# Placing the weight-slice refills on ScalarE and VectorE in the last job of each projection stage

A Trainium2 kernel in raw Bass, reviewed for correctness before it was run.

## The reference

~~~python
import math
import jax
import jax.numpy as jnp
from jax import lax
import numpy as np
D_MODEL = 1024
BATCH = 1
SEQ = 1024
DEPTH = 1
HEAD_DIM = 64
A_GROUPS = ((128, 1), (512, 4), (2048, 16))
A_HEADS = 4
A_QKV_COLS = len(A_GROUPS) * 3 * A_HEADS * HEAD_DIM
A_OUT = A_HEADS * HEAD_DIM
B_Q_HEADS = 8
B_KV_HEADS = 2
B_GROUP = B_Q_HEADS // B_KV_HEADS
B_WINDOW = 128
B_Q_COLS = B_Q_HEADS * HEAD_DIM
B_KV_COLS = B_KV_HEADS * HEAD_DIM
M_HEADS = 4
M_HEAD_DIM = 128
M_Q_COLS = M_HEADS * M_HEAD_DIM
MEM_LEN = 256
IN_SPLITS = (A_QKV_COLS,
             A_QKV_COLS + B_Q_COLS,
             A_QKV_COLS + B_Q_COLS + B_KV_COLS,
             A_QKV_COLS + B_Q_COLS + 2 * B_KV_COLS)
IN_COLS = IN_SPLITS[-1] + M_Q_COLS
N_BRANCH = 3
D_FF = 2816
CONV_WIDTH = 3
ROPE_THETA = 500000.0
ROPE_DIM_FRAC = 4
BLOCK = 128
EPS = 1e-6
kernel_name = 'hybrid_dilated_swa_memory_convffn'
def rmsnorm(t, gain):
    tf = t.astype(jnp.float32)
    y = tf * lax.rsqrt(jnp.mean(tf * tf, axis=-1, keepdims=True) + EPS)
    return (y * gain.astype(jnp.float32)).astype(t.dtype)
def rope_partial(t, positions):
    dh = t.shape[-1]
    rot = dh // ROPE_DIM_FRAC
    half = rot // 2
    freqs = jnp.exp(jnp.arange(half, dtype=jnp.float32) * (-2.0 * math.log(ROPE_THETA) / rot))
    ang = positions.astype(jnp.float32)[:, :, None, None] * freqs
    cos, sin = jnp.cos(ang), jnp.sin(ang)
    t1 = t[..., :half].astype(jnp.float32)
    t2 = t[..., half:rot].astype(jnp.float32)
    rotated = jnp.concatenate([t1 * cos - t2 * sin, t2 * cos + t1 * sin], axis=-1).astype(t.dtype)
    return jnp.concatenate([rotated, t[..., rot:]], axis=-1)
def banded_attn(q, k, v, max_dist, sink=None):
    assert max_dist <= BLOCK
    n, hk, g, L, dh = q.shape
    nb = -(-L // BLOCK)
    pad = nb * BLOCK - L
    q = jnp.pad(q, ((0, 0), (0, 0), (0, 0), (0, pad), (0, 0))).reshape(n, hk, g, nb, BLOCK, dh)
    k = jnp.pad(k, ((0, 0), (0, 0), (0, pad), (0, 0))).reshape(n, hk, nb, BLOCK, dh)
    v = jnp.pad(v, ((0, 0), (0, 0), (0, pad), (0, 0))).reshape(n, hk, nb, BLOCK, dh)
    def with_prev(t):
        prev = jnp.pad(t, ((0, 0), (0, 0), (1, 0), (0, 0), (0, 0)))[:, :, :-1]
        return jnp.concatenate([prev, t], axis=3)
    kw, vw = with_prev(k), with_prev(v)
    s = jnp.einsum('nhgbqd,nhbkd->nhgbqk', q, kw).astype(jnp.float32) * (dh ** -0.5)
    qi = jnp.arange(BLOCK)[:, None]
    kj = jnp.arange(2 * BLOCK)[None, :]
    dist = qi + BLOCK - kj
    band = (dist >= 0) & (dist <= max_dist)
    blk = jnp.arange(nb)[:, None, None]
    mask = band[None] & ((blk > 0) | (kj[None] >= BLOCK))
    s = jnp.where(mask, s, -jnp.inf)
    lse = jax.nn.logsumexp(s, axis=-1)
    if sink is not None:
        lse = jnp.logaddexp(lse, sink.astype(jnp.float32)[None, :, :, None, None])
    p = jnp.exp(s - lse[..., None])
    o = jnp.einsum('nhgbqk,nhbkd->nhgbqd', p.astype(v.dtype), vw)
    o = o.reshape(n, hk, g, nb * BLOCK, dh)[:, :, :, :L]
    lse = lse.reshape(n, hk, g, nb * BLOCK)[:, :, :, :L]
    return o, lse
def to_residue(t, d):
    b, s, h, dh = t.shape
    return t.reshape(b, s // d, d, h, dh).transpose(0, 2, 3, 1, 4).reshape(b * d, h, s // d, dh)
def from_residue(t, d):
    nd, h, L = t.shape[:3]
    rest = t.shape[3:]
    t = t.reshape(nd // d, d, h, L, *rest)
    t = jnp.moveaxis(t, 3, 1)
    return t.reshape(nd // d, L * d, h, *rest)
def dilated_mixture_attn(qkv_a, positions, q_gain, k_gain):
    b, s = qkv_a.shape[:2]
    outs, lses = [], []
    for gi, (window, dil) in enumerate(A_GROUPS):
        q = rope_partial(rmsnorm(qkv_a[:, :, gi, 0], q_gain[gi]), positions)
        k = rope_partial(rmsnorm(qkv_a[:, :, gi, 1], k_gain[gi]), positions)
        v = qkv_a[:, :, gi, 2]
        o, lse = banded_attn(to_residue(q, dil)[:, :, None], to_residue(k, dil),
                             to_residue(v, dil), window // dil)
        outs.append(from_residue(o[:, :, 0], dil))
        lses.append(from_residue(lse[:, :, 0], dil))
    w = jax.nn.softmax(jnp.stack(lses), axis=0)
    o = jnp.einsum('gbshd,gbsh->bshd', jnp.stack(outs), w.astype(qkv_a.dtype))
    return o.reshape(b, s, A_OUT)
def sink_swa_gqa(q, k, v, positions, q_gain, k_gain, sinks):
    b, s = q.shape[:2]
    q = rope_partial(rmsnorm(q, q_gain), positions)
    k = rope_partial(rmsnorm(k, k_gain), positions)
    qg = q.reshape(b, s, B_KV_HEADS, B_GROUP, HEAD_DIM).transpose(0, 2, 3, 1, 4)
    o, _ = banded_attn(qg, k.transpose(0, 2, 1, 3), v.transpose(0, 2, 1, 3),
                       B_WINDOW - 1, sink=sinks.reshape(B_KV_HEADS, B_GROUP))
    return o.transpose(0, 3, 1, 2, 4).reshape(b, s, B_Q_COLS)
def memory_attn(mq, mem, mem_gain, w_kv, q_gain, k_gain):
    b, s = mq.shape[:2]
    m = mem.shape[1]
    kv = (rmsnorm(mem, mem_gain) @ w_kv).reshape(b, m, 2, M_HEADS, M_HEAD_DIM)
    mk = rmsnorm(kv[:, :, 0], k_gain)
    mv = kv[:, :, 1]
    q = rmsnorm(mq.reshape(b, s, M_HEADS, M_HEAD_DIM), q_gain)
    sc = jnp.einsum('bshd,bmhd->bhsm', q, mk).astype(jnp.float32) * (M_HEAD_DIM ** -0.5)
    p = jax.nn.softmax(sc, axis=-1)
    o = jnp.einsum('bhsm,bmhd->bshd', p.astype(mv.dtype), mv)
    return o.reshape(b, s, M_Q_COLS)
def conv_ffn(h, w_up, conv_w, conv_b, w_down):
    s = h.shape[1]
    u = h @ w_up
    up = jnp.pad(u, ((0, 0), (CONV_WIDTH - 1, 0), (0, 0)))
    c = conv_b
    for j in range(CONV_WIDTH):
        c = c + conv_w[j] * up[:, j:j + s]
    a, g = jnp.split(c, 2, axis=-1)
    return (jax.nn.silu(a) * g) @ w_down
def setup_inputs(seed: int = 0) -> dict:
    key = jax.random.key(seed)
    ks = jax.random.split(key, 32)
    f32 = jnp.float32
    L = DEPTH
    def w(k, shape, fan_in):
        return jax.random.normal(k, shape, f32) * (fan_in ** -0.5)
    def gain(k, shape):
        return 1.0 + 0.02 * jax.random.normal(k, shape, f32)
    positions = (jax.random.randint(ks[2], (BATCH, 1), 0, 1024, dtype=jnp.int32)
                 + jnp.arange(SEQ, dtype=jnp.int32)[None, :])
    return {
        'x': jax.random.normal(ks[0], (BATCH, SEQ, D_MODEL), f32),
        'mem': jax.random.normal(ks[1], (BATCH, MEM_LEN, D_MODEL), f32),
        'positions': positions,
        'attn_norm': gain(ks[3], (L, D_MODEL)),
        'w_in': w(ks[4], (L, D_MODEL, IN_COLS), D_MODEL),
        'a_q_norm': gain(ks[5], (L, len(A_GROUPS), HEAD_DIM)),
        'a_k_norm': gain(ks[6], (L, len(A_GROUPS), HEAD_DIM)),
        'b_q_norm': gain(ks[7], (L, HEAD_DIM)),
        'b_k_norm': gain(ks[8], (L, HEAD_DIM)),
        'b_sinks': jax.random.normal(ks[9], (L, B_Q_HEADS), f32),
        'mem_norm': gain(ks[10], (L, D_MODEL)),
        'w_mem_kv': w(ks[11], (L, D_MODEL, 2 * M_Q_COLS), D_MODEL),
        'm_q_norm': gain(ks[12], (L, M_HEAD_DIM)),
        'm_k_norm': gain(ks[13], (L, M_HEAD_DIM)),
        'w_o_a': w(ks[14], (L, A_OUT, D_MODEL), A_OUT),
        'w_o_b': w(ks[15], (L, B_Q_COLS, D_MODEL), B_Q_COLS),
        'w_o_m': w(ks[16], (L, M_Q_COLS, D_MODEL), M_Q_COLS),
        'w_gate': w(ks[17], (L, D_MODEL, N_BRANCH * D_MODEL), D_MODEL),
        'b_gate': 0.01 * jax.random.normal(ks[18], (L, N_BRANCH * D_MODEL), f32),
        'w_out': w(ks[19], (L, D_MODEL, D_MODEL), D_MODEL),
        'ffn_norm': gain(ks[20], (L, D_MODEL)),
        'w_up': w(ks[21], (L, D_MODEL, 2 * D_FF), D_MODEL),
        'conv_w': w(ks[22], (L, CONV_WIDTH, 2 * D_FF), CONV_WIDTH),
        'conv_b': 0.01 * jax.random.normal(ks[23], (L, 2 * D_FF), f32),
        'w_down': w(ks[24], (L, D_FF, D_MODEL), D_FF),
    }
def reference(x, mem, positions, attn_norm, w_in, a_q_norm, a_k_norm, b_q_norm, b_k_norm,
              b_sinks, mem_norm, w_mem_kv, m_q_norm, m_k_norm, w_o_a, w_o_b, w_o_m,
              w_gate, b_gate, w_out, ffn_norm, w_up, conv_w, conv_b, w_down):
    b, s, _ = x.shape
    for l in range(DEPTH):
        h = rmsnorm(x, attn_norm[l])
        proj = h @ w_in[l]
        qkv_a, b_q, b_k, b_v, m_q = jnp.split(proj, IN_SPLITS, axis=-1)
        qkv_a = qkv_a.reshape(b, s, len(A_GROUPS), 3, A_HEADS, HEAD_DIM)
        o_a = dilated_mixture_attn(qkv_a, positions, a_q_norm[l], a_k_norm[l])
        o_b = sink_swa_gqa(b_q.reshape(b, s, B_Q_HEADS, HEAD_DIM),
                           b_k.reshape(b, s, B_KV_HEADS, HEAD_DIM),
                           b_v.reshape(b, s, B_KV_HEADS, HEAD_DIM),
                           positions, b_q_norm[l], b_k_norm[l], b_sinks[l])
        o_m = memory_attn(m_q, mem, mem_norm[l], w_mem_kv[l], m_q_norm[l], m_k_norm[l])
        gates = jax.nn.sigmoid((h @ w_gate[l] + b_gate[l]).astype(jnp.float32))
        gates = gates.astype(x.dtype).reshape(b, s, N_BRANCH, D_MODEL)
        merged = (gates[:, :, 0] * (o_a @ w_o_a[l])
                  + gates[:, :, 1] * (o_b @ w_o_b[l])
                  + gates[:, :, 2] * (o_m @ w_o_m[l]))
        x = x + merged @ w_out[l]
        x = x + conv_ffn(rmsnorm(x, ffn_norm[l]), w_up[l], conv_w[l], conv_b[l], w_down[l])
    return x
_drawn_inputs = setup_inputs
def setup_inputs(seed=0):
    import zlib
    import numpy as np
    out = dict(_drawn_inputs(seed))
    spreads = {}
    factors = {'attn_norm': 8.0,
     'a_q_norm': 8.0,
     'a_k_norm': 8.0,
     'b_q_norm': 8.0,
     'b_k_norm': 8.0,
     'b_sinks': 55.203,
     'mem_norm': 8.0,
     'm_q_norm': 8.0,
     'm_k_norm': 8.0,
     'b_gate': 33.767,
     'ffn_norm': 10.677,
     'conv_b': 20.917}
    for name, (base, spread) in spreads.items():
        noise = np.random.default_rng([zlib.crc32(name.encode()), seed]).standard_normal(out[name].shape)
        drawn = base * np.exp(spread * noise) if base else spread * noise
        out[name] = jnp.asarray(drawn.astype(out[name].dtype))
    for name, factor in factors.items():
        out[name] = (out[name] * factor).astype(out[name].dtype)
    return out
~~~

## The kernel before

This version deadlocked:

~~~text
DeadlockException: Deadlock detected!
simulate(): machine quiescent with 42 timeline(s) still parked — deadlock:
  core 0 I-1998: parked on SemWait { wait: SyncWait { sync_type: semaphore, id: 139, ant_name: Some("w_used"), wait_mode: sem_ge_imm, wait_value: Some(42), wait_reg: None }, receive_overhead_ns: 8 }
  core 0 I-2000: parked on DeviceAcquire { device: Engine { engine: Activation, component: WAIT_STAGE }, role: OTHER, parts: DeviceParts { mask: 65535, mode: 0 } }
  core 0 I-2002: parked on DeviceAcquire { device: Engine { engine: Activation, component: WAIT_STAGE }, role: OTHER, parts: DeviceParts { mask: 65535, mode: 0 } }
  core 0 I-2004: parked on DeviceAcquire { device: Engine { engine: Activation, component: WAIT_STAGE }, role: OTHER, parts: DeviceParts { mask: 65535, mode: 0 } }
  core 0 I-2006: parked on DeviceAcquire { device: Engine { engine: Activation, component: WAIT_STAGE }, role: OTHER, parts: DeviceParts { mask: 65535, mode: 0 } }
  core 0 I-252: parked on SemWait { wait: SyncWait { sync_type: semaphore, id: 138, ant_name: Some("w_lo_dve"), wait_mode: sem_ge_imm, wait_value: Some(45), wait_reg: None }, receive_overhead_ns: 0 }
  core 0 I-3622: parked on SemWait { wait: SyncWait { sync_type: semaphore, id: 136, ant_name: Some("w_hi_done"), wait_mode: sem_ge_imm, wait_value: Some(50), wait_reg: None }, receive_overhead_ns: 7 }
[cut]
~~~

Parts that the change does not touch are left out, as marked.

~~~python
import math
from collections import namedtuple
from contextlib import ExitStack
import concourse.bass as bass
import numpy as np
from concourse import mybir
F32 = mybir.dt.float32
F32R = mybir.dt.float32r
I32 = mybir.dt.int32
ALU = mybir.AluOpType
ACT = mybir.ActivationFunctionType
AX = mybir.AxisListType
P = 128
EPS = 1e-6
MASKED = 1e30
START_MIN = 3e38
ROPE_THETA = 500000.0
ROT = 16
HALF = ROT // 2
STAGES = [
    ("A", 0, 0, 0, 512, 256, 8),
    ("memk", 0, 0, 0, 512, 0, 2),
# ... lines 23 to 28 left out
JOBS = [(s, t) for s, st in enumerate(STAGES) for t in range(st[6])]
KIND = [STAGES[s][0] for s, _ in JOBS]
NJ = len(JOBS)
UNITS_OF = {"memk": 0, "memv": 0, "A": 2, "B": 4, "M": 2}
UNITS = [(j, u) for j in range(NJ) for u in range(UNITS_OF[KIND[j]])]
NU = len(UNITS)
LAG = 2
X_GROUP = (0, 1, 2, 2, 3, 3, 4, 4, 5, 5)
X_TURNS = {(0, 2): ((1, 0), (1, 1)), (1, 0): ((2, 0), (2, 1)), (1, 3): ((3, 0), (3, 1))}
X_TURNS.update({(n - 2, 3 * h): ((n, h),) for n in range(4, 10) for h in range(2)})
RQ, RK = 3, 5
RP = 3
BATCHES = {"memk": 1, "memv": 0, "A": 1, "B": 2, "M": 1}
def count(kinds, upto):
    return sum(k in kinds for k in KIND[:max(upto, 0)])
QK_KINDS = ("memk", "A", "B", "M")
V_KINDS = ("memv", "A", "B")
HAS_Q = ("A", "B", "M")
HAS_K = ("memk", "A", "B")
# ... lines 48 to 53 left out
def whole(row):
    return 4 + 2 * row, 2
W0, W1 = (0, 2), (2, 2)
RAW_PLACES = ([W0, W1] + [half_of(r, h) for r in (6, 7, 8, 9) for h in range(2)] +
              [W0, W1] + [half_of(r, h) for r in (6, 7) for h in range(2)] +
              [whole(8), whole(9), W0, W1, whole(6), whole(7), W0, W1] +
              [whole(6), whole(7), W0, W1] * 4 +
              [W0, W1, whole(2), whole(4)] * 2)
def raw_place(n):
    return RAW_PLACES[n - 8]
def raw_group(n):
    if n < 8:
        return 2 + n
    first = raw_place(n)[0]
    return first // 2 if first < 4 else 2 + first - 16 if first >= 16 else 3 if first == 8 else 5
def raw_before(n):
    def pieces(m):
        return set(range(raw_place(m)[0], sum(raw_place(m)))) if m >= 8 else set()
    return next((m for m in range(n - 1, -1, -1) if raw_group(m) == raw_group(n) or pieces(m) & pieces(n)), None)
def raw_uses(n):
    return sum(raw_group(m) == raw_group(n) for m in range(n + 1))
def strided(j):
    return 0 <= j < NJ and STAGES[JOBS[j][0]][1] > 0
def gathers(upto):
    return sum(strided(j) for j in range(upto))
def has_prev(j):
    s, t = JOBS[j]
    kind, order = STAGES[s][:2]
    if kind == "M":
        return True
    return t > 0 if order == 0 else (t % 2 == 1 if order == 1 else False)
def step_slices(j):
    n = UNITS_OF[KIND[j - LAG]] if 0 <= j - LAG < NJ else 0
    if j >= LAG and n == 0 and 0 < UNITS_OF[KIND[j - LAG - 1]]:
        return [0, 2, 4]
    return {0: [], 2: [1, 4], 4: [0, 2, 4, 6]}[n]
STEPS = []
for _j in range(NJ + LAG):
    _units = [n for n, (j, _) in enumerate(UNITS) if j == _j - LAG]
    STEPS += _units or [None] * len(step_slices(_j))
def at(do, step):
    if 0 <= step < len(STEPS) and STEPS[step] is not None:
        do(STEPS[step])
TURN_AT = {"memk": (6, 7), "memv": (6, 7), "A": (6, 7), "B": (5, 7), "M": (6, 7)}
B_BEHIND = {"A": 3, "B": 6}
def parts(kind):
    behind = B_BEHIND.get(kind)
    order = []
    for k in range(8):
        order.append(("a", k))
        if behind is not None and k >= behind:
            order.append(("b", k - behind))
    if behind is not None:
        order += [("b", k) for k in range(8 - behind, 8)]
    cost = {"a": 2, "b": 1}
    total = sum(cost[p] for p, _ in order)
    steps, run, k = [], 0, 0
    for part, slice_ in order:
        run += cost[part]
        ended = []
        while k < 8 and 8 * run >= (k + 1) * total:
            ended.append(k)
            k += 1
        steps.append((part, slice_, ended))
    return steps
def low_on_pool(n):
    return n in (0, 2, 4, 6, 7)
def low_count(n):
    on_pool = sum(low_on_pool(m) for m in range(n + 1))
    return on_pool, n + 1 - on_pool
def layer(nc, x, mem, positions, attn_norm, w_in, a_q_norm, a_k_norm, b_q_norm, b_k_norm, b_sinks,
          mem_norm, w_mem_kv, m_q_norm, m_k_norm, w_o_a, w_o_b, w_o_m, w_gate, b_gate, w_out,
          ffn_norm, w_up, conv_w, conv_b, w_down, out):
    S, D = x.shape[1], x.shape[2]
    NT, NK = S // P, D // P
    FF = w_down.shape[1]
    x_t = x[0].rearrange("(t p) d -> t p d", p=P)
    mem_t = mem[0].rearrange("(t p) d -> t p d", p=P)
    out_t = out[0].rearrange("(t p) d -> t p d", p=P)
    stats_dram = [nc.dram_tensor(f"stats_{g}", (S, 8), F32, kind="Internal").ap() for g in range(2)]
    factor_dram = nc.dram_tensor("factors", (12, S), F32, kind="Internal").ap()
    with ExitStack() as whole:
        def sb(name, shape, dt=F32, ctx=whole):
            return ctx.enter_context(nc.sbuf_tensor(name, shape, dt))
        def sem(name):
            return whole.enter_context(nc.semaphore(name))
        ps = whole.enter_context(nc.psum_tensor("ps", [P, 8, 512], F32))
        act_hi = sb("act_hi", [P, NK, S], F32R)
        act_lo = sb("act_lo", [P, NK, S], F32R)
        ident = sb("ident", [P, P])
        ident_ready = sem("ident_ready")
        half_power = sb("half_power", [P, 16])
        with ExitStack() as mixers:
            attn_out = sb("attn_out", [P, 10, S], ctx=mixers)
        with ExitStack() as early:
            sb("below_mem", [P, 2, S], ctx=early)
            mem_parts = sb("mem_parts", [P, 4, S], F32R, ctx=early)
            sb("below_gathered", [P, 2, S], ctx=early)
            gathered_odd = sb("gathered_odd", [P, 2, NK, P], F32R, ctx=early)
        attn_lo = sb("attn_lo", [P, 10, S], F32R)
        w_raw = sb("w_raw", [P, 2, 768])
        staging = w_raw[:].rearrange("p a n -> p (a n)")
        first_gate = staging[:, 0:NK * P].rearrange("p (k n) -> p k n", n=P)
        o_raw = staging[:, 0:10 * P].rearrange("p (i n) -> p i n", n=P)
        wo_raw = staging.rearrange("p (a n) -> p a n", n=512)
        first_gate_in = sem("g_in0")
        x1, spare = attn_out[:, 0:NT, :], attn_out[:, NT:NT + 2, :]
        gates_dram = nc.dram_tensor("gates", (NK * 3, P, S), F32, kind="Internal").ap()
        input_projections(nc, x_t, mem_t, positions, attn_norm, w_in, a_q_norm, a_k_norm, b_q_norm,
                          b_k_norm, b_sinks, mem_norm, w_mem_kv, m_q_norm, m_k_norm, w_gate, w_raw, first_gate,
                          first_gate_in, stats_dram, factor_dram, ps, act_hi, act_lo, ident, ident_ready, half_power, attn_out,
                          mem_parts, gathered_odd)
        with ExitStack() as middle:
            taps = sb("taps", [P, 4, 2 * FF // P], ctx=middle)
            bias = sb("gate_bias", [P, 3 * NK], ctx=middle)
            x1_stats = sb("x1_stats", [P, NK + 2 * NT], ctx=middle)
            f_in = [sem(f"f_in{b}") for b in range(4)]
            edge = Edge(*[sem(n) for n in Edge._fields])
            with ExitStack() as gating:
                g_hi = sb("g_hi", [P, 3, NK, P], F32R, ctx=gating)
                g_lo = sb("g_lo", [P, 3, NK, P], F32R, ctx=gating)
                g_raw = sb("g_raw", [P, 2, NK, P], ctx=gating)
            with ExitStack() as branches:
                merged = sb("merged", [P, NK, S], ctx=branches)
                attn_hi = sb("attn_hi", [P, 10, S], F32R, ctx=branches)
                o_hi = sb("o_hi", [P, 10, P], F32R, ctx=branches)
                o_lo = sb("o_lo", [P, 10, P], F32R, ctx=branches)
                gate = sb("gate", [P, 3, S], ctx=branches)
            with ExitStack() as projecting:
                sb("below_wo", [P, NK - 1, S], ctx=projecting)
                wo = sb("wo", [P, 2 * NK, 2, 512], F32R, ctx=projecting)
            with ExitStack() as ending:
                late_slot = sb("late_slot", [P, 2, S], F32R, ctx=ending)
            ffn_area = sb("ffn_area", [P, NK, S], ctx=middle)
            f_hi = sb("f_hi", [P, 7, 512], F32R, ctx=middle)
# ... lines 189 to 197 left out
NRAW_O = 3
def load_w_out(sp, w_out, wo_raw, wo_in, n):
    NK = w_out.shape[1] // P
# ... lines 201 to 208 left out
def input_projections(nc, x_t, mem_t, positions, attn_norm, w_in, a_q_norm, a_k_norm, b_q_norm, b_k_norm,
                      b_sinks, mem_norm, w_mem_kv, m_q_norm, m_k_norm, w_gate, w_raw, first_gate, first_gate_in, stats_dram, factor_dram, ps, act_hi, act_lo,
                      ident, ident_ready, half_power, attn_out, mem_parts, gathered_odd):
    NK, S = act_hi.shape[1], act_hi.shape[2]
    NX = 10
    inv_d = 1.0 / (NK * P)
    with ExitStack() as ctx:
        def sb(name, shape, dt=F32):
            return ctx.enter_context(nc.sbuf_tensor(name, shape, dt))
        def sem(name):
            return ctx.enter_context(nc.semaphore(name))
        w_hi = sb("w_hi", [P, NK, 768], F32R)
        with ExitStack() as loading:
            w_first = loading.enter_context(nc.sbuf_tensor("w_first", [P, NK, 768], F32))
# ... lines 223 to 234 left out
        with ExitStack() as dilated:
            gathered_even = dilated.enter_context(nc.sbuf_tensor("gathered_even", [P, 2, NK, P], F32R))
# ... lines 237 to 281 left out
        PB, TQ, SC, PT, OB = 2, 3, 4, 6, 7
# ... lines 283 to 288 left out
        prob_turn = ps[:, PT, :].rearrange("p (e b n) -> p e b n", e=2, b=2)
        last_job_of = {s: max(j for j in range(NJ) if JOBS[j][0] == s) for s in range(len(STAGES))}
        merge_from = next(j for j in range(NJ) if KIND[j] == "B") + 2
        MERGE_AT = [(merge_from + 2 + m // 3, (1, 3, 5)[m % 3]) for m in range(12)]
# ... lines 293 to 315 left out
        def w_split(eng, n):
            on_pool, on_dve = low_count(n)
            eng.wait_ge(w_lo_pool, on_pool)
            if on_dve:
                eng.wait_ge(w_lo_dve, on_dve)
        def w_low(eng, n):
            na, nb = STAGES[n // 8][4:6]
            eng.wait_ge(w_hi_done, n + 1)
# ... lines 324 to 328 left out
        def columns(a, j):
            s, t = JOBS[j]
            if STAGES[s][1] == 1:
                return a[:].rearrange("p k (b i r) -> p r b k i", b=2, r=4)[:, t // 2, t % 2]
# ... lines 333 to 348 left out
        def unit_stats(n, e):
            j, u = UNITS[n]
            s, t = JOBS[j]
            if KIND[j] == "A":
                g = STAGES[s][2]
# ... lines 354 to 441 left out
        def _(pool):
# ... lines 443 to 466 left out
            def norm_and_rope(j):
                s, t = JOBS[j]
                kind, order, g = STAGES[s][:3]
                if kind not in QK_KINDS:
# ... lines 471 to 480 left out
                if i == 0:
                    pool.wait_ge(const_in, 16 * 7)
                parts = {"memk": ((0, 4, 640),), "A": ((0, 4, 64 * g), (4, 8, 192 + 64 * g)),
                         "B": ((0, 8, 384), (8, 10, 448)), "M": ((0, 4, 512),)}[kind]
                for h0, h1, off in parts:
                    ins = pool.tensor_tensor(buf[:, h0:h1, :], buf[:, h0:h1, :],
                                             gains[:, off:off + dh].unsqueeze(1).to_broadcast([P, h1 - h0, dh]), ALU.mult)
                    if dh == 64 or (h0, h1, off) != parts[-1]:
                        link(ins)
                if dh == 128:
# ... lines 491 to 506 left out
            x_rms(0)
            w_low(pool, 0)
            w_low(pool, 2)
            x_low(pool, 0)
            x_rms(1)
            for k in (4, 6, 7):
                w_low(pool, k)
            x_rms(2)
            x_rms(3)
# ... lines 516 to 527 left out
        def _(act):
# ... lines 529 to 543 left out
            def sines():
                act.wait_ge(angles_ready, 1)
                act.activation(turns[:, :, :], angle[:, :, :], ACT.Sin).then_inc(sines_ready, 1)
            def cast_slice(n):
                _, _, _, col, na, nb, _ = STAGES[n // 8]
                act.wait_ge(raw_in[raw_group(n)], 16 * raw_uses(n))
# ... lines 550 to 552 left out
            def squares(j):
# ... lines 554 to 565 left out
                if kind in V_KINDS:
                    t = JOBS[j][1]
                    if kind == "memv":
                        ins = act.activation(v_mem[:, t, :], proj_a(j), ACT.Copy)
# ... lines 570 to 580 left out
                    return
                act.wait_ge(turned, batches(j) + 1)
                before = units_before(j - RQ + 1)
                if before:
                    act.wait_ge(scored, before)
                nb = 2 if kind == "A" else 4
                scale = -(1.0 / math.sqrt(128 if kind == "M" else 64))
                act.activation(q_ring[:, j % RQ, 0:nb, :], ps[:, TQ, :].rearrange("p (b n) -> p b n", n=P)[:, 0:nb, :],
                               ACT.Copy, scale=scale).then_inc(q_done, 1)
            def exps(n):
                j, u = UNITS[n]
                kind, (s, t) = KIND[j], JOBS[j]
                act.wait_ge(min_done, n + 1)
                c0 = 0 if has_prev(j) else P
                for e in range(2):
                    low, total = unit_stats(n, e)
                    src = scores[:, e, :] if kind == "M" else prob[:, n % RP, e, c0:256]
                    if kind == "M" and n >= RP and e == 0:
                        act.wait_ge(prob_turned, n - RP + 1)
                    ins = act.activation(prob[:, n % RP, e, c0:256], src, ACT.Exp, bias=low, scale=-1.0, accum_out=total)
                    if e == 0:
                        link(ins)
                ins.then_inc(exp_done, 1)
                if kind == "B":
                    b = count_b(n)
                    act.wait_ge(sink_gap, b + 1)
                    act.activation(small[:, n % RP, 4:6], small[:, n % RP, 4:6], ACT.Exp).then_inc(sink_exp, 1)
            def copy_probs(n):
                c0 = 0 if has_prev(UNITS[n][0]) else 1
                act.wait_ge(prob_turned, n + 1)
                if n >= 2:
                    act.wait_ge(pv_done, n - 1)
                act.activation(prob_t[:, n % 2, :, c0:2, :], prob_turn[:, :, c0:2, :], ACT.Copy).then_inc(prob_copied, 1)
            act.wait_ge(gain_turned, 1)
            act.activation(norm_gain[:].rearrange("p a k -> p (a k)"), ps[:, OB, 0:2 * NK], ACT.Copy).then_inc(gain_ready, 1)
            x_square(0)
            for k in range(3):
                cast_slice(k)
            x_high(0)
            x_square(1)
            for k in range(3, 8):
                cast_slice(k)
            x_high(1)
            x_square(2)
            x_square(3)
            n = 0
            for j in range(NJ + LAG + 1):
                if 0 <= j - 1 < NJ:
                    squares(j - 1)
                if 4 <= j + 3 < NX:
                    x_square(j + 3)
                if j == 1:
                    sines()
                if strided(j + 1):
                    gather_high(j + 1)
                for k in range(8):
                    if k in step_slices(j):
                        at(exps, n)
                        at(copy_probs, n - 2)
                        n += 1
                    if j == 1 and k in (1, 5):
                        x_high(2 if k == 1 else 3)
                    if k == 4 and 4 <= j + 2 < NX:
                        x_high(j + 2)
                    if 0 <= j - 1 < NJ and k == TURN_AT[KIND[j - 1]][0]:
                        copy_q(j - 1)
                    if j in last_job_of.values() and JOBS[j][0] + 1 < len(STAGES):
                        cast_slice(8 * (JOBS[j][0] + 1) + k)
                if j == merge_from:
                    act.wait_ge(shift_ready, 1)
                    act.activation(merge["e"][:], merge["e"][:], ACT.Exp).then_inc(shift_exp, 1)
            copy_probs(NU - 2)
            copy_probs(NU - 1)
        @block.vector
        def _(dve):
            chain = [0]
            def link(ins):
                chain[0] += 1
                ins.then_inc(dve_chain, 1)
                dve.wait_ge(dve_chain, chain[0])
            def x_scale(n):
                dve.wait_ge(x_rstd, n + 1)
                dve.tensor_scalar(x_slot[n], x_slot[n], row_rstd[:, n:n + 1], None, ALU.mult).then_inc(x_scaled, 1)
            def x_gain(n, h):
                dve.wait_ge(x_turned, 2 * n + h + 1)
                if n == 0:
                    dve.wait_ge(gain_ready, 1)
                g = norm_gain[:, n // 8, 4 * h:4 * h + 4].unsqueeze(2).to_broadcast([P, 4, P])
                dve.tensor_tensor(x_slot[n][:, 512 * h:512 * h + 512].rearrange("p (k n) -> p k n", n=P),
                                  x_half(n, h).rearrange("p (k n) -> p k n", n=P), g, ALU.mult).then_inc(x_gained, 1)
            def angles():
                dve.wait_ge(pos_in, 16 * 4)
                dve.wait_ge(const_in, 16 * 7)
                link(dve.tensor_scalar(neg_sink[:, :], neg_sink[:, :], -1.0, None, ALU.mult))
                dve.wait_ge(masks_built, 1)
                link(dve.tensor_reduce(parity[:, 1:2], prob[:, 1, 1, 0:64], AX.X, ALU.add))
                link(dve.tensor_scalar(parity[:, 0:1], parity[:, 1:2], -1.0, MASKED, ALU.mult, ALU.add))
                own = masks[:, 3, :].rearrange("p (i h) -> p h i", h=2)
                for h in range(2):
                    ins = dve.tensor_scalar(own[:, h, :], own[:, h, :], parity[:, h:h + 1], None, ALU.max)
                    if h == 0:
                        link(ins)
                link(ins)
                link(dve.tensor_copy(pos_f[:], pos_i[:]))
                for part in range(2):
                    link(dve.tensor_tensor(angle[:, part, :].rearrange("p (o f) -> p o f", f=HALF),
                                           pos_f[:].rearrange("p o t -> p (o t)").unsqueeze(2).to_broadcast([P, 24, HALF]),
                                           freq[:].unsqueeze(1).to_broadcast([P, 24, HALF]), ALU.mult))
            def reduce_angles():
                magic = 1.5 * 2.0 ** 23
                two_pi = 2.0 * math.pi
                part1 = 6.28125
                part2 = 507.0 / 262144.0
                part3 = two_pi - part1 - part2
                link(dve.tensor_scalar(turns[:, 0, :], angle[:, 0, :], 1.0 / two_pi, 0.25, ALU.mult, ALU.add))
                link(dve.tensor_scalar(turns[:, 0, :], turns[:, 0, :], magic, None, ALU.add))
                link(dve.tensor_scalar(turns[:, 1, :], angle[:, 1, :], 1.0 / two_pi, magic, ALU.mult, ALU.add))
                link(dve.tensor_scalar(turns[:, :, :], turns[:, :, :], -magic, None, ALU.add))
                for part in (part1, part2, part3):
                    link(dve.scalar_tensor_tensor(out=angle[:, :, :], in0=turns[:, :, :], scalar=-part, in1=angle[:, :, :],
                                                  op0=ALU.mult, op1=ALU.add))
                link(dve.tensor_scalar(angle[:, 0, :], angle[:, 0, :], math.pi / 2, None, ALU.add))
                dve.tensor_scalar(angle[:, :, :], angle[:, :, :], 3.1415925, -3.1415925, ALU.min, ALU.max).then_inc(angles_ready, 1)
            def rope_tables():
                dve.wait_ge(sines_ready, 1)
                cos_v = turns[:, 0, :].rearrange("p (o f) -> p o f", f=HALF)
                sin_v = turns[:, 1, :].rearrange("p (o f) -> p o f", f=HALF)
                rc = rope_cos[:].rearrange("p o t f -> p (o t) f")
                rs = rope_sin[:].rearrange("p o t f -> p (o t) f")
                link(dve.tensor_copy(rc[:, :, 0:HALF], cos_v))
                link(dve.tensor_copy(rc[:, :, HALF:ROT], cos_v))
                link(dve.tensor_scalar(rs[:, :, 0:HALF], sin_v, -1.0, None, ALU.mult))
                dve.tensor_copy(rs[:, :, HALF:ROT], sin_v).then_inc(rope_ready, 1)
                dve.wait_ge(rope_ready, 1)
            def sum_squares(j):
# ... lines 716 to 752 left out
            def copy_k(j):
                kind, t = KIND[j], JOBS[j][1]
                if kind not in HAS_K:
                    return
# ... lines 757 to 769 left out
            def minima(n):
                j, u = UNITS[n]
                kind, (s, t) = KIND[j], JOBS[j]
                order = STAGES[s][1]
                dve.wait_ge(scored, n + 1)
# ... lines 775 to 814 left out
            def copy_out(n):
                j, u = UNITS[n]
                kind, (s, t) = KIND[j], JOBS[j]
                dve.wait_ge(pv_done, n + 1)
                if kind == "M":
# ... lines 820 to 854 left out
                pair, g, half = merge_batch(m)
                dve.wait_ge(factor_in[(m // 2) % 2], 32 * (m // 4 + 1))
                dst = attn_out[:, pair, half * 512:(half + 1) * 512]
                rows = factor_rows[:, (m // 2) % 2, half * 512:(half + 1) * 512]
                if g == 0:
                    dve.tensor_tensor(dst, rows, dst, ALU.mult).then_inc(factor_used, 1)
                    dve.wait_ge(factor_used, m + 1)
                    return
                src = attn_out[:, 2 * g + pair, :]
                if g == 1:
                    src = src.rearrange("p (r b i) -> p b i r", r=4, b=2)[:, half]
                    rows, dst = (a.rearrange("p (i r) -> p i r", r=4) for a in (rows, dst))
                else:
                    src = src.rearrange("p (t i) -> p i t", t=8)[:, half * 64:(half + 1) * 64]
                    rows, dst = (a.rearrange("p (i t) -> p i t", t=8) for a in (rows, dst))
                dve.tensor_tensor(src, rows, src, ALU.mult).then_inc(factor_used, 1)
                dve.wait_ge(factor_used, m + 1)
                dve.tensor_tensor(dst, dst, src, ALU.add).then_inc(group_added, 1)
                dve.wait_ge(group_added, 4 * pair + 2 * (g - 1) + half + 1)
            x_scale(0)
            w_low(dve, 1)
            for h in range(2):
                x_gain(0, h)
            w_low(dve, 3)
            x_scale(1)
            w_low(dve, 5)
            for h in range(2):
                x_gain(1, h)
            angles()
            x_low(dve, 1)
            x_scale(2)
            reduce_angles()
            x_scale(3)
            n = 0
            for j in range(NJ + LAG + 1):
                if 0 <= j - 1 < NJ:
                    sum_squares(j - 1)
                if j == 1:
                    rope_tables()
                    for h in range(2):
                        x_gain(2, h)
                if 4 <= j + 2 < NX:
                    x_gain(j + 2, 0)
                if 0 <= j - 1 < NJ and 0 not in step_slices(j):
                    normalise(j - 1)
                for k in range(8):
                    if k in step_slices(j):
                        at(minima, n)
                        at(divide, n - 1)
                        at(copy_out, n - 3)
                        n += 1
                    if k == 0 and 0 in step_slices(j) and 0 <= j - 1 < NJ:
                        normalise(j - 1)
                    if k == 3 and j == 1:
                        for h in range(2):
                            x_gain(3, h)
                    if k == 3 and 4 <= j + 2 < NX:
                        x_gain(j + 2, 1)
                    if k == 5 and j == 1:
                        x_low(dve, 3)
                    if k == 5 and 4 <= j + 2 < NX and j % 2 == 1:
                        x_low(dve, j + 2)
                    if k == 6 and 4 <= j + 3 < NX:
                        x_scale(j + 3)
                    if 0 <= j - 1 < NJ and k == TURN_AT[KIND[j - 1]][KIND[j - 1] == "B"]:
                        copy_k(j - 1)
                    if j in last_job_of.values() and JOBS[j][0] + 1 < len(STAGES):
                        w_low(dve, 8 * (JOBS[j][0] + 1) + k)
                    if (j, k) in MERGE_AT:
                        merge_use(MERGE_AT.index((j, k)))
                if j == merge_from:
                    merge_factors()
            divide(NU - 1)
            copy_out(NU - 3)
            copy_out(NU - 2)
            copy_out(NU - 1)
        @block.tensor
        def _(pe):
            pe.wait_ge(ident_ready, 1)
            pe.wait_ge(gain_in, 32)
            pe.transpose(ps[:, OB, 0:2 * NK], gain_rows, ident[0:2 * NK, 0:2 * NK]).then_inc(gain_turned, 1)
            def turn_x(n, h):
                pe.wait_ge(x_scaled, n + 1)
                if n == 1:
                    pe.wait_ge(gain_ready, 1)
                elif n in (2, 3):
                    pe.wait_ge(x_gained, 2 * n - 4 + h + 1)
                elif n >= 4 and h == 0:
                    bank_free(n - 3, 0)
                elif n >= 4:
                    pe.wait_ge(x_gained, 2 * n + 1)
                for k in range(4):
                    ins = pe.transpose(x_half(n, h)[:, k * P:(k + 1) * P], x_slot[n][:, (4 * h + k) * P:(4 * h + k + 1) * P],
                                       ident[:])
                ins.then_inc(x_turned, 1)
            for h in range(2):
                turn_x(0, h)
            def project(j, part, k):
                s, t = JOBS[j]
                kind, order, _, _, na, nb, tiles = STAGES[s]
                n = 8 * s + k
                if part == "a" and k == 0:
                    if kind in ("memk", "memv"):
                        x_split(pe, NX - 1 + t)
                    elif s == 0:
                        x_split(pe, t + 1)
                    if strided(j):
                        pe.wait_ge(hi_gathered, gathers(j) + 1)
                        pe.wait_ge(lo_gathered, gathers(j) + 1)
                    if j >= 2:
                        if count(QK_KINDS, j - 1):
                            pe.wait_ge(sq_done, count(QK_KINDS, j - 1))
                            pe.wait_ge(normed, count(QK_KINDS, j - 1))
                        if count(V_KINDS, j - 1):
                            pe.wait_ge(v_done, count(V_KINDS, j - 1))
                if part == "b" and k == 0 and j >= 1:
                    pe.wait_ge(v_done, count(V_KINDS, j))
                    if KIND[j - 1] == "B":
                        pe.wait_ge(normed, count(QK_KINDS, j))
                if part == "a" and t == 0:
                    w_split(pe, n)
                if kind in ("memk", "memv"):
                    hi, lo = (p[:, k, :] for p in x_parts(8 + t))
                elif strided(j):
                    hi, lo = (gathered(j)[:, p, k, :] for p in range(2))
                else:
                    hi, lo = (m[:, k, t * P:(t + 1) * P] for m in (act_hi, act_lo))
                dst, cols = (proj_a(j)[:, 0:na], slice(0, na)) if part == "a" else (proj_b, slice(na, na + nb))
                for i, (lhs, w) in enumerate(((hi, w_hi), (hi, w_lo), (lo, w_hi))):
                    ins = pe.matmul(dst, lhs, w[:, k, cols], start=(k == 0 and i == 0), stop=(k == 7 and i == 2))
                if part == "a" and nb:
                    return
                if t == tiles - 1:
                    ins.then_inc(w_used, 1)
                    if k == 7:
# ... lines 990 to 1073 left out
            for j in range(NJ + LAG + 1):
                if j == 2:
                    pe.wait_ge(x_gained, 6)
                if j == 3:
                    pe.wait_ge(x_gained, 8)
                for part, slice_, ended in (parts(KIND[j]) if j < NJ else [(None, None, [k]) for k in range(8)]):
                    if j < NJ:
                        project(j, part, slice_)
                    for k in ended:
                        if k in step_slices(j):
                            at(score, n)
# ... lines 1085 to 1096 left out
BR = 3
BRANCH_TILES = [(0, 2), (6, 4), (2, 4)]
O_TILES = [(0, 2), (2, 4), (6, 4)]
WO_SLOT = [1, 2, 7, 8, 9, 10, 3, 4, 5, 6, 11, 12, 13, 14, 15, 0]
def gates_and_outputs(nc, x_t, w_gate, b_gate, w_o_a, w_o_b, w_o_m, w_out, ffn_norm, conv_w, conv_b, w_up, ps,
# ... lines 1102 to 1104 left out
    NT, NK, D = x1.shape[1], act_hi.shape[1], x1.shape[2]
    NG, UN, NS = BR * NK, 2 * BR, 2 * NK
    AT = attn_hi.shape[1]
    SPLIT_FROM = 3
    TAPS = taps.shape[2]
    taps_raw = spare[0:TAPS, 0, 0:4 * P].rearrange("p (j n) -> p j n", j=4)
    HALF = [slice(0, 512), slice(512, 1024)]
    with ExitStack() as ctx:
        def sem(name):
            return ctx.enter_context(nc.semaphore(name))
# ... lines 1115 to 1129 left out
        SUMS = [(t, 0) for t in range(4)] + [(t, 1) for t in range(4)] + [(t, h) for t in range(4, NT) for h in range(2)]
# ... lines 1131 to 1460 left out
def feed_forward(nc, sem, w_up, w_down, out_t, ps, act_hi, act_lo, attn_out, attn_lo, staging, taps, ffn_area, late_slot,
                 f_hi, f_lo, t_all, s1_odd, f_in, edge):
    NK, S, NT = act_hi.shape[1], act_hi.shape[2], 8
    FT = w_down.shape[1] // P
    H = S // 2
    HALF = [slice(0, H), slice(H, S)]
    z_dram = nc.dram_tensor("z", (FT, P, S), F32, kind="Internal").ap()
    x1_dram = nc.dram_tensor("x1_kept", (NT, P, S), F32, kind="Internal").ap()
# ... lines 1469 to 1492 left out
    ORDER = ([(0, P1), (0, P2), (1, P1), (1, P2)] + [(p, i) for p in range(2) for i in (P6, P5, P7, P4, P3)]
             + [(p, i) for p in range(2, FT) for i in range(7)])
    def done(p, i):
        return ORDER.index((p, i)) + 1
    CASTS = ([(0, "A1"), (1, "A1"), (0, "S12"), (0, "S34"), (0, "A22")] + [(1, part) for part in ("S12", "A22", "S34")]
# ... lines 1498 to 1507 left out
    LAST_READ = {P6: U2, P5: C22, P2: C11, P7: U3, P4: C21, P3: C12}
    SUM_ORDER = [(0, U2), (0, C11), (1, C11)] + [(p, n) for p in range(FT) for n in (U2, C11, U3, U4, C22, C21, C12)
# ... lines 1510 to 1512 left out
    def bank_of(p, i):
        return done(p, i) % 8
    def bank(p, i):
        return ps[:, bank_of(p, i), :]
# ... lines 1517 to 1521 left out
    PARTS = {"A1": (0, 0, S), "A22": (1, H, S)}
    PLACE = {"A1": (A11, A12), "A22": (A22, A22), "S12": (S1, S2), "S34": (S3, S4)}
# ... lines 1524 to 1527 left out
    def part_source(p, part):
# ... lines 1529 to 1534 left out
        return sums_raw[:, a - S1:b - S1 + 1, :].rearrange("p a n -> p (a n)")
    def part_place(p, part, parts, first):
        if p < 2 and part == "A1":
            return first[:, p, :]
        a, b = PLACE[part]
        return parts[:, a:b + 1, :].rearrange("p a n -> p (a n)")
    def sums_split(eng):
        eng.wait_ge(t_lo_pool, 1)
# ... lines 1543 to 1559 left out
    def wd_free(eng, k):
# ... lines 1561 to 1563 left out
        elif k < 9:
            eng.wait_ge(p_done, done(FT - 1, P7))
        elif k < 20:
            eng.wait_ge(p_done, done(FT - 1, P3))
        elif k == 20:
            eng.wait_ge(tapped, 4 * FT)
# ... lines 1570 to 1573 left out
    WD_LOADS = [6, 6, 5, 5]
# ... lines 1575 to 1583 left out
    BANK = [(bank_of(FT - 1, 0) - 1 + i) % 8 for i in range(8)]
# ... lines 1585 to 1694 left out
    def scalar(act):
        def t_high(j, tiles):
            a, b = tiles
            act.wait_ge(edge.t_made, 4 * (b - 1) + (2, 3, 1)[j] if b else 0)
            if j == 2:
                act.wait_ge(p_done, done(1, P2))
            else:
                act.wait_ge(edge.out_done, 2 * NT)
            dst = t_all[:, j, 0, :, a * P:b * P].rearrange("p k (j n) -> p j k n", n=P)
            act.activation(dst, (t1_raw, t2_raw, t3_raw)[j][:, a:b], ACT.Copy).then_inc(t_hi_done, 1)
        def cast(p, part):
# ... lines 1706 to 1711 left out
            elif part != "A1" or p > 2:
                act.wait_ge(p_done, done(p - 1, {"S12": P5, "A1": P2, "A22": P4, "S34": P3}[part]))
            high(act, p, part)
        def first_copy(p):
            act.wait_ge(p_done, done(p, P1))
            if p >= 2:
                act.wait_ge(summed, summed_count(p - 2, C11))
# ... lines 1719 to 1835 left out
    def vector(dve):
# ... lines 1837 to 1849 left out
        def u2_sum(p):
            dve.wait_ge(copied, copied_count(p))
            dve.wait_ge(p_done, done(p, P6))
            dve.tensor_tensor(u2, bank(p, P6), s1(p), ALU.add).then_inc(summed, 1)
        def c11_sum(p):
            dve.wait_ge(p_done, done(p, P2))
            dve.wait_ge(copied, copied_count(p))
            if p == 0:
# ... lines 1858 to 1861 left out
        def u3_u4_sums(p):
            dve.wait_ge(p_done, done(p, P7))
            dve.wait_ge(summed, summed_count(p, U2))
            dve.tensor_tensor(u3, bank(p, P7), u2, ALU.add).then_inc(summed, 1)
# ... lines 1866 to 1871 left out
        def c21_sum(p):
            dve.wait_ge(p_done, done(p, P4))
            dve.tensor_tensor(u(p)[:, 1, HALF[0]], u3, bank(p, P4), ALU.subtract).then_inc(summed, 1)
        def c12_sum(p):
            dve.wait_ge(p_done, done(p, P3))
            dve.wait_ge(summed, summed_count(p, U4))
            dve.tensor_tensor(u(p)[:, 0, HALF[1]], bank(p, P3), u2, ALU.add).then_inc(summed, 1)
# ... lines 1879 to 2019 left out
_INS = ['x', 'mem', 'positions', 'attn_norm', 'w_in', 'a_q_norm', 'a_k_norm', 'b_q_norm', 'b_k_norm', 'b_sinks',
        'mem_norm', 'w_mem_kv', 'm_q_norm', 'm_k_norm', 'w_o_a', 'w_o_b', 'w_o_m', 'w_gate', 'b_gate', 'w_out',
        'ffn_norm', 'w_up', 'conv_w', 'conv_b', 'w_down']
_OUTS = [((1, 1024, 1024), 'float32')]
def kernel(**inputs):
# ... lines 2025 to 2030 left out
    for name in _INS:
        a = _np.ascontiguousarray(inputs[name])
        arrays[f"in_{name}_dram"] = a
        args.append(nc.dram_tensor(f"in_{name}_dram", a.shape, _mybir.dt.from_np(a.dtype), kind="ExternalInput").ap())
    for i, (shape, dtype) in enumerate(_OUTS):
        dt = _mybir.dt.from_np(_np.dtype(dtype))
        args.append(nc.dram_tensor(f"out_{i}_dram", shape, dt, kind="ExternalOutput").ap())
# ... lines 2038 to 2041 left out
~~~

## The change

The last job of a stage frees its weight slices one at a time, and ScalarE and VectorE refill them with the next stage's high and low parts while the job runs. The column-b matmuls trail the column-a matmuls by `B_BEHIND` slices, so slice k is not free at step k. The new `released` helper reads the order from `parts` and lists the slices whose last matmul precedes each step. Both refilling engines then take exactly those slices at that step, which should remove the deadlock at the change from stage B to stage M.

~~~diff
--- before.py
+++ after.py
@@ -117,8 +117,18 @@
         steps.append((part, slice_, ended))
     return steps
 def low_on_pool(n):
     return n in (0, 2, 4, 6, 7)
+def released(kind, step):
+    last = "b" if kind in B_BEHIND else "a"
+    done = []
+    for part, k, ended in parts(kind):
+        done += [k] if part == last else []
+        if step in ended:
+            return done
+        if ended:
+            done = []
+    return done
 def low_count(n):
     on_pool = sum(low_on_pool(m) for m in range(n + 1))
     return on_pool, n + 1 - on_pool
 def layer(nc, x, mem, positions, attn_norm, w_in, a_q_norm, a_k_norm, b_q_norm, b_k_norm, b_sinks,
@@ -644,9 +654,10 @@
                         x_high(j + 2)
                     if 0 <= j - 1 < NJ and k == TURN_AT[KIND[j - 1]][0]:
                         copy_q(j - 1)
                     if j in last_job_of.values() and JOBS[j][0] + 1 < len(STAGES):
-                        cast_slice(8 * (JOBS[j][0] + 1) + k)
+                        for i in released(KIND[j], k):
+                            cast_slice(8 * (JOBS[j][0] + 1) + i)
                 if j == merge_from:
                     act.wait_ge(shift_ready, 1)
                     act.activation(merge["e"][:], merge["e"][:], ACT.Exp).then_inc(shift_exp, 1)
             copy_probs(NU - 2)
@@ -918,9 +929,10 @@
                         x_scale(j + 3)
                     if 0 <= j - 1 < NJ and k == TURN_AT[KIND[j - 1]][KIND[j - 1] == "B"]:
                         copy_k(j - 1)
                     if j in last_job_of.values() and JOBS[j][0] + 1 < len(STAGES):
-                        w_low(dve, 8 * (JOBS[j][0] + 1) + k)
+                        for i in released(KIND[j], k):
+                            w_low(dve, 8 * (JOBS[j][0] + 1) + i)
                     if (j, k) in MERGE_AT:
                         merge_use(MERGE_AT.index((j, k)))
                 if j == merge_from:
                     merge_factors()
~~~

## The check

The check is the build for the chip, then a run in the instruction-level simulator with its race detector on. The run must end, and the outputs must be finite and agree with the reference within bounds. The ways it can end:

A. it passes
B. a data race: two accesses to the same memory (SBUF, PSUM or DRAM) that nothing orders, a PSUM bank conflict among them
C. a semaphore race: a wait that different increments can meet, or an increment or clear that is not ordered with a wait and can change what the wait sees
D. deadlock or hang: instructions wait on each other for ever, whether the build finds the cycle, the simulator stops, or the run times out
E. NaN or inf turns up in an output or on the way
F. wrong values: finite, but they differ from the reference by more than the check allows
G. a read of memory that was never written or still holds another tile's data, or an access out of bounds
H. the build refuses the kernel: no space, an operand or instruction that the hardware rules do not allow, or a check of the builder such as low-precision accumulation
I. the chip stops the program with an error

## The review, before the run

**The old cycle.** `w_used >= 42` is the wait of `cast_slice(49)`, which refills slice 1 after the last B job. That job is j = 35, given the seven stages implied by the 48 entries of `RAW_PLACES`. ScalarE issued this cast at k = 1. With `B_BEHIND["B"] = 6`, TensorE runs a0..a6, b0, a7, b1, ..., and b1 comes after step 4. Step 4 presumably needs the `copy_probs` that ScalarE issues at k = 2. That closes the cycle and matches the parked list.

**What `released` returns.**
- A: costs add to 24, and steps 0..7 end at a1, a2, b0, b1, b2, b3, b4, b7. The lists are [], [], [0], [1], [2], [3], [4], [5,6,7].
- B: steps end at a1, a2, a4, a5, b0, b1, b4, b7. The lists are [], [], [], [], [0], [1], [2,3,4], [5,6,7].
- memk and memv: [k] at step k, as before.

No entry ends two steps: the threshold is 3 against a cost of at most 2 for A and B, and 2 against 2 for the others. Every slice therefore appears once and in ascending order. The counts of `w_hi_done`, `w_lo_dve` and `raw_in` are unchanged.

**Order against TensorE.** `if part == "a" and nb: return` puts the `w_used` increment on the b matmul, and a_k always precedes b_k. The `last = "b"` choice is therefore right. TensorE runs `project` before the step work in `for k in ended`. A cast at step k thus waits only for matmuls ahead of TensorE's own step k. ScalarE issues `exps`, `copy_probs` and `copy_q` of that step before the cast. VectorE issues `minima`, `divide`, `copy_out`, `normalise` and `copy_k` before `w_low`. In the visible code, TensorE's next step needs nothing behind the new waits.

**b0 in job 35.** It waits for `v_done` and `normed` of job 34. These come from `squares` at the head of ScalarE's job and `normalise` at VectorE's k = 0, both ahead of any refill.

**Raw staging, the tightest case.** Slices 48..55 use W0, W1, whole(2), whole(4) twice. Load 52 needs low 48 (step 4), and cast 52 is at step 6. Load 53 needs low 49 (step 5), while loads 54 and 55 need lows 50 and 51 (step 6). Casts 53..55 are at step 7. The A transitions have more room: cast 4 is at step 6 and low 0 at step 2. Each load depends on an earlier low, so there is no cycle.

**Job 7.** `x_high(9)` at k = 4 needs `x_gain(9, 1)` at VectorE's k = 3. VectorE's refill there needs only b1, which ends TensorE's step 3. This is safe.

**Races.** `w_low` waits for `w_hi_done`, and that cast waited for `w_used`, so both weight buffers keep their order. M outputs into attn_out rows 2..5 come from job 39 on, after VectorE consumed raw rows 2 and 4 in job 35.

**PSUM.** The a and b groups interleave. The Trainium skill's page "PSUM — Partial Sum Buffer" says a starting matmul clears bits over its whole bank. `PB = 2` is separated from the other named banks; the definition of `proj_a` is not shown. The change does not touch this layout.

**Next stage.** All eight refills are issued by step 7 of the last job. `w_split(pe, n)` in the next job can therefore be met, at worst with a stall.

**Least trusted place.** The sync queue's program is hidden. `merge_use(10)` at (35, 3) and `merge_use(11)` at (35, 5) need the last factor rows. Low 48 moved from step 0 to step 4. If that factor load sits behind raw load 52 in the same queue, VectorE and the queue block each other. The old run passed `merge_use(8)`, so the fifth factor load was issued. The sixth waits only for work in job 34 and would naturally precede load 52. Code after job 35 was not reached in the old run either.

**Numerics.** Operands, shapes and accumulation order are unchanged.

Chances: A 0.74, B 0.06, C 0.02, D 0.10, E 0.01, F 0.04, G 0.01, H 0.01, I 0.01.

Forecast: A

## The result

The version failed with a data race.

~~~text
RaceCondition: Single-core race (core 0)
WRITE(prob_t) without proper synchronization with prior op WRITE(prob_t) which is Activation instruction #539, but this WRITE is only synchronized with Activation instructions through #538.
Prior Instruction I-2310 : ACT Activation wait:S[pv_done]>=94 out=[dt.float32@prob_t_set+512:[[1024, 128], [1, 512]]] in=[dt.float32@ps_set+3072:[[4096, 128], [1, 512]], 0, 1, 0] func=ActivationFunctionType.Copy  update:S[prob_copied]++1
Current Instruction I-2316 : ACT Activation wait:S[pv_done]>=94 out=[dt.float32@prob_t_set+512:[[1024, 128], [1, 512]]] in=[dt.float32@ps_set+3072:[[4096, 128], [1, 512]], 0, 1, 0] func=ActivationFunctionType.Copy  update:S[prob_copied]++1
~~~

## The repair

A later version passed the same check. Against the failing version:

~~~diff
--- before.py
+++ after.py
@@ -78,19 +78,19 @@
     return sum(strided(j) for j in range(upto))
 def has_prev(j):
     s, t = JOBS[j]
     kind, order = STAGES[s][:2]
     if kind == "M":
         return True
     return t > 0 if order == 0 else (t % 2 == 1 if order == 1 else False)
 def step_slices(j):
     n = UNITS_OF[KIND[j - LAG]] if 0 <= j - LAG < NJ else 0
-    if j >= LAG and n == 0 and 0 < UNITS_OF[KIND[j - LAG - 1]]:
+    if LAG <= j < NJ + LAG and n == 0 and 0 < UNITS_OF[KIND[j - LAG - 1]]:
         return [0, 2, 4]
     return {0: [], 2: [1, 4], 4: [0, 2, 4, 6]}[n]
 STEPS = []
 for _j in range(NJ + LAG):
     _units = [n for n, (j, _) in enumerate(UNITS) if j == _j - LAG]
     STEPS += _units or [None] * len(step_slices(_j))
 def at(do, step):
     if 0 <= step < len(STEPS) and STEPS[step] is not None:
         do(STEPS[step])
~~~

## Why

The fault is in `step_slices`, which the change did not touch. Its condition is `if j >= LAG and n == 0 and 0 < UNITS_OF[KIND[j - LAG - 1]]:`, with no upper bound on j. The list `STEPS` is built over `range(NJ + LAG)`, but ScalarE, VectorE and TensorE run `for j in range(NJ + LAG + 1)`.

On the extra trip j = NJ + LAG, `0 <= j - LAG < NJ` is false, so n is 0. `KIND[j - LAG - 1]` is the last job's kind, which has units. The function therefore returns `[0, 2, 4]`, three steps that have no entry in `STEPS`.

Write L for `len(STEPS)`, which is ScalarE's step counter when that trip begins.
- k = 0: `at(exps, L)` is out of range, and `at(copy_probs, n - 2)` reaches step L-2 and calls `copy_probs(NU - 2)`.
- k = 2: step L-1 gives `copy_probs(NU - 1)`.
- k = 4: step L is out of range, so nothing runs.

The lines after the loop then call `copy_probs(NU - 2)` and `copy_probs(NU - 1)` again.

The message fits this. `pv_done` >= 94 is `act.wait_ge(pv_done, n - 1)` with n = 95. The destination offset 512 in a row of 1024 is slot 95 % 2 = 1 of `prob_t`. The source offset 3072 is 6 × 512, the start of bank `PT`. Both printed instructions are therefore `copy_probs(95)`. Two calls for one unit arise only on the extra trip and in the tail, for NU - 2 and NU - 1; every job has an even number of units, so 95 is NU - 1.

Between the two, ScalarE has only the repeated `copy_probs(94)`. The second `copy_probs(95)` waits for counts that its first issue already needed, so nothing proves that the first one has completed.

"Only synchronized … through #538" fits `copy_probs(94)` as #538. If the transpose of unit 95 into the single `PT` bank waits for the copy of unit 94, then `prob_turned` >= 96 implies that #538 is done. That would also explain why the repeated copy of 94 was not the pair reported. The TensorE lines behind this are left out, so it is an inference.

VectorE has the same surplus. On the extra trip `at(divide, n - 1)` reaches NU - 1, and `at(copy_out, n - 3)` reaches steps L-3 to L-1, the last three units if the last two jobs have two units each, as kind M has. The tail issues `divide(NU - 1)` and the three `copy_out` calls again. What a second `divide` would do is not shown.

The repair's single line, `if LAG <= j < NJ + LAG and n == 0 and 0 < UNITS_OF[KIND[j - LAG - 1]]:`, gives `[]` at j = NJ + LAG. The counters stay at L and the tail issues each remaining unit once. For every j below NJ + LAG the result is unchanged. No wait was added. The surplus instructions are gone, so this is a cure, and the later version passed.

`released` and its two call sites have nothing to do with the race. They remain in the passing version. The failing run reached the end of the ScalarE loop, past the `w_used` wait of the earlier deadlock. That deadlock had kept the extra trip from being reached.

The evidence does not settle what TensorE issues on the extra trip, where the shown `at(score, n)` is out of range if its counter is the same and the calls after it are left out, nor which other races or wrong values would have followed.

## On a chip

Probably harmful, resting on the code: the repeated `copy_probs(94)` is issued after the first `copy_probs(95)`, when `PT` has already been refilled for unit 95, and its waits, `prob_turned` >= 95 and `pv_done` >= 93, are already met by then. It can thus put unit 95's probabilities into slot 0 while unit 94's product may still need it; whether TensorE has read slot 0 by then depends on lines left out. The reported pair alone looks milder, because ScalarE's queue is strict FIFO by the Trainium skill's page "PSUM — Partial Sum Buffer" and both writes copy the same data unless `PT` is rewritten between them; not run on a chip.

## The review in hindsight

The review's analysis of `released` held: the deadlock was gone and the refill order stood. The miss lies behind one line, true in itself: "Code after job 35 was not reached in the old run either." It named the unproven stretch but did not trace the step calls to the end of the loop. It assumed that code which the change leaves alone was sound, although the old run had not reached it.

The visible lines were enough. `STEPS` is built with `for _j in range(NJ + LAG)`, while the engine loops use `range(NJ + LAG + 1)`. Evaluating `step_slices(NJ + LAG)` gives `[0, 2, 4]`, because the last job's kind has units. With the counter at L, `at(copy_probs, n - 2)` then issues the last two units, and the two calls after the loop issue them again. Comparing the number of `copy_probs` calls with NU would have shown two too many, on one `prob_t` buffer of two slots.

The sync queue, which the review trusted least, was not where this run failed. B received 0.06.

## What to carry to other kernels

When a change removes a deadlock, the code behind the old stopping point may run for the first time, so review it as new code up to the last instruction. For a software pipeline, evaluate the step function on the first and the last trip of every loop that uses it, and compare that range with the range that built the schedule. Count the calls per unit over loop and tail together: each unit should be issued exactly once. A call repeated with the same wait values, on semaphores that nothing clears, finds them already met, so its waits do not order it after its first issue.
